# Output projection: new order and timing of the PSUM bank reads, operand sums prepared three slots ahead, and the weight-block sums moved later in the attention phase

A Trainium2 kernel in raw Bass, reviewed for correctness before it was run.

## The reference

~~~python
import math
import jax, jax.numpy as jnp
from jax import lax
import numpy as np
D_MODEL = 1024
BATCH = 1
SEQ = 1024
DEPTH = 1
N_META = 16
D_INNER = 2 * D_MODEL
D_ATTN = D_INNER // 4
D_CONV = D_INNER // 4
D_SSM = D_INNER // 2
ATTN_HEADS = 4
ATTN_QK_DIM = D_ATTN // (2 * ATTN_HEADS)
ATTN_V_DIM = 2 * ATTN_QK_DIM
SCONV_WIDTH = 3
SSM_HEAD_DIM = 64
SSM_HEADS = D_SSM // SSM_HEAD_DIM
SSM_GROUPS = 4
SSM_STATE = 128
SSM_CONV_WIDTH = 4
SSM_CONV_DIM = D_SSM + 2 * SSM_GROUPS * SSM_STATE
CHUNK = 128
N_PAD = CHUNK - N_META
NORM_EPS = 1e-5
MASK_VALUE = -1e30
IN_SPLIT_SIZES = (D_ATTN, D_ATTN, D_ATTN, D_ATTN,
                  D_CONV, D_CONV, D_CONV, D_CONV,
                  D_SSM, SSM_CONV_DIM, SSM_HEADS)
N_IN = sum(IN_SPLIT_SIZES)
IN_SPLIT_POINTS = tuple(int(s) for s in np.cumsum(IN_SPLIT_SIZES)[:-1])
kernel_name = "hybrid_diffattn_shortconv_ssd_meta"
def rmsnorm(x, w):
    xf = x.astype(jnp.float32)
    y = xf * lax.rsqrt(jnp.mean(xf * xf, axis=-1, keepdims=True) + NORM_EPS)
    return (y * w.astype(jnp.float32)).astype(x.dtype)
def gated_group_rmsnorm(y, z, w):
    u = (y.astype(jnp.float32) * jax.nn.silu(z.astype(jnp.float32)))
    shp = u.shape
    u = u.reshape(shp[:-1] + (SSM_GROUPS, shp[-1] // SSM_GROUPS))
    u = u * lax.rsqrt(jnp.mean(u * u, axis=-1, keepdims=True) + NORM_EPS)
    return (u.reshape(shp) * w.astype(jnp.float32)).astype(z.dtype)
def causal_dwconv(u, w):
    k, c = w.shape
    return lax.conv_general_dilated(
        u, w[:, None, :].astype(u.dtype), window_strides=(1,), padding=[(k - 1, 0)],
        dimension_numbers=('NWC', 'WIO', 'NWC'), feature_group_count=c)
def pad_front(a):
    return jnp.pad(a, [(0, 0), (N_PAD, 0)] + [(0, 0)] * (a.ndim - 2))
def diff_attention(q, k, v, lam):
    b, lp = q.shape[:2]
    nblk = lp // CHUNK
    scale = ATTN_QK_DIM ** -0.5
    kpos = jnp.arange(lp)
    qb = q.reshape(b, nblk, CHUNK, ATTN_HEADS, 2, ATTN_QK_DIM).swapaxes(0, 1)
    starts = jnp.arange(nblk) * CHUNK
    def one_block(args):
        qi, s0 = args
        qpos = s0 + jnp.arange(CHUNK)
        mask = (kpos[None, :] <= qpos[:, None]) & (kpos[None, :] >= N_PAD)
        s = jnp.einsum('bqhmd,bkhmd->bhmqk', qi, k).astype(jnp.float32) * scale
        p = jax.nn.softmax(jnp.where(mask, s, MASK_VALUE), axis=-1)
        a = p[:, :, 0] - lam * p[:, :, 1]
        return jnp.einsum('bhqk,bkhe->bqhe', a.astype(v.dtype), v)
    o = lax.map(one_block, (qb, starts))
    return o.swapaxes(0, 1).reshape(b, lp, ATTN_HEADS, ATTN_V_DIM)
def diff_attention_branch(q, k, v, lam_params, sub_norm_w, layer):
    b, l = q.shape[:2]
    lam_init = 0.8 - 0.6 * math.exp(-0.3 * layer)
    lp = lam_params.astype(jnp.float32)
    lam = jnp.exp(jnp.sum(lp[0] * lp[1])) - jnp.exp(jnp.sum(lp[2] * lp[3])) + lam_init
    q = pad_front(q.reshape(b, l, ATTN_HEADS, 2, ATTN_QK_DIM))
    k = pad_front(k.reshape(b, l, ATTN_HEADS, 2, ATTN_QK_DIM))
    v = pad_front(v.reshape(b, l, ATTN_HEADS, ATTN_V_DIM))
    o = diff_attention(q, k, v, lam)[:, N_PAD:]
    o = rmsnorm(o, sub_norm_w) * (1.0 - lam_init)
    return o.reshape(b, l, D_ATTN)
def short_conv_branch(gate_b, gate_c, hin, conv_w):
    return gate_b * causal_dwconv(gate_c * hin, conv_w)
def ssd_scan(x, dt, a, bm, cm):
    b, lp, nh, p = x.shape
    g, n = bm.shape[-2:]
    r = nh // g
    c = lp // CHUNK
    xc = (x.astype(jnp.float32) * dt[..., None]).reshape(b, c, CHUNK, g, r, p)
    bc = bm.astype(jnp.float32).reshape(b, c, CHUNK, g, n)
    cc = cm.astype(jnp.float32).reshape(b, c, CHUNK, g, n)
    adt = jnp.transpose((a * dt).reshape(b, c, CHUNK, g, r), (0, 1, 3, 4, 2))
    acum = jnp.cumsum(adt, axis=-1)
    causal = jnp.tril(jnp.ones((CHUNK, CHUNK), dtype=bool))
    seg = acum[..., :, None] - acum[..., None, :]
    lmat = jnp.exp(jnp.where(causal, seg, -jnp.inf))
    cb = jnp.einsum('bclgn,bcsgn->bcgls', cc, bc)
    y_diag = jnp.einsum('bcgls,bcgrls,bcsgrp->bclgrp', cb, lmat, xc)
    decay_s = jnp.exp(acum[..., -1:] - acum)
    states = jnp.einsum('bclgn,bcgrl,bclgrp->bcgrpn', bc, decay_s, xc)
    chunk_decay = jnp.exp(acum[..., -1])
    def step(carry, inp):
        st, dec = inp
        return carry * dec[..., None, None] + st, carry
    init = jnp.zeros((b, g, r, p, n), jnp.float32)
    _, prev = lax.scan(step, init, (states.swapaxes(0, 1), chunk_decay.swapaxes(0, 1)))
    prev = prev.swapaxes(0, 1)
    y_off = jnp.einsum('bclgn,bcgrpn,bcgrl->bclgrp', cc, prev, jnp.exp(acum))
    return (y_diag + y_off).reshape(b, lp, nh, p)
def ssd_branch(z, xbc, dt_raw, conv_w, conv_b, a_log, dt_bias, d_skip, norm_w):
    b, l = z.shape[:2]
    xbc = jax.nn.silu(causal_dwconv(xbc, conv_w) + conv_b.astype(xbc.dtype))
    xs, bm, cm = jnp.split(xbc, [D_SSM, D_SSM + SSM_GROUPS * SSM_STATE], axis=-1)
    xs = xs.reshape(b, l, SSM_HEADS, SSM_HEAD_DIM)
    bm = bm.reshape(b, l, SSM_GROUPS, SSM_STATE)
    cm = cm.reshape(b, l, SSM_GROUPS, SSM_STATE)
    dt = jax.nn.softplus(dt_raw.astype(jnp.float32) + dt_bias.astype(jnp.float32))
    a = -jnp.exp(a_log.astype(jnp.float32))
    y = ssd_scan(pad_front(xs), pad_front(dt), a, pad_front(bm), pad_front(cm))[:, N_PAD:]
    y = y + xs.astype(jnp.float32) * d_skip.astype(jnp.float32)[:, None]
    return gated_group_rmsnorm(y.reshape(b, l, D_SSM), z, norm_w)
def setup_inputs(seed: int = 0) -> dict:
    key = jax.random.key(seed)
    ks = jax.random.split(key, 16)
    nrm = jax.random.normal
    dt0 = jnp.exp(jax.random.uniform(ks[11], (DEPTH, SSM_HEADS), minval=math.log(1e-3), maxval=math.log(1e-1)))
    return {
        "x": nrm(ks[0], (BATCH, SEQ, D_MODEL), jnp.float32),
        "meta_tokens": nrm(ks[1], (N_META, D_MODEL), jnp.float32),
        "norm_w": 1.0 + 0.02 * nrm(ks[2], (DEPTH, D_MODEL), jnp.float32),
        "w_in": nrm(ks[3], (DEPTH, D_MODEL, N_IN), jnp.float32) * D_MODEL ** -0.5,
        "w_out": nrm(ks[4], (DEPTH, D_INNER, D_MODEL), jnp.float32) * D_INNER ** -0.5,
        "attn_lambda": 0.1 * nrm(ks[5], (DEPTH, 4, ATTN_QK_DIM), jnp.float32),
        "attn_norm_w": 1.0 + 0.02 * nrm(ks[6], (DEPTH, ATTN_V_DIM), jnp.float32),
        "sconv_w": nrm(ks[7], (DEPTH, SCONV_WIDTH, D_CONV), jnp.float32) * SCONV_WIDTH ** -0.5,
        "ssm_conv_w": nrm(ks[8], (DEPTH, SSM_CONV_WIDTH, SSM_CONV_DIM), jnp.float32) * SSM_CONV_WIDTH ** -0.5,
        "ssm_conv_b": 0.02 * nrm(ks[9], (DEPTH, SSM_CONV_DIM), jnp.float32),
        "ssm_a_log": jnp.log(jax.random.uniform(ks[10], (DEPTH, SSM_HEADS), minval=1.0, maxval=16.0)),
        "ssm_dt_bias": dt0 + jnp.log(-jnp.expm1(-dt0)),
        "ssm_d": 1.0 + 0.02 * nrm(ks[12], (DEPTH, SSM_HEADS), jnp.float32),
        "ssm_norm_w": 1.0 + 0.02 * nrm(ks[13], (DEPTH, D_SSM), jnp.float32),
        "final_norm_w": 1.0 + 0.02 * nrm(ks[14], (D_MODEL,), jnp.float32),
    }
def reference(x, meta_tokens, norm_w, w_in, w_out, attn_lambda, attn_norm_w, sconv_w,
              ssm_conv_w, ssm_conv_b, ssm_a_log, ssm_dt_bias, ssm_d, ssm_norm_w, final_norm_w):
    b = x.shape[0]
    meta = jnp.broadcast_to(meta_tokens.astype(x.dtype)[None], (b, N_META, D_MODEL))
    h = jnp.concatenate([meta, x], axis=1)
    for layer in range(DEPTH):
        u = rmsnorm(h, norm_w[layer])
        proj = jnp.einsum('bld,de->ble', u, w_in[layer])
        (q, k, v, g_attn, c_b, c_c, c_h, g_conv, z, xbc, dt) = jnp.split(proj, IN_SPLIT_POINTS, axis=-1)
        y_attn = diff_attention_branch(q, k, v, attn_lambda[layer], attn_norm_w[layer], layer) * jax.nn.silu(g_attn)
        y_conv = short_conv_branch(c_b, c_c, c_h, sconv_w[layer]) * jax.nn.silu(g_conv)
        y_ssm = ssd_branch(z, xbc, dt, ssm_conv_w[layer], ssm_conv_b[layer], ssm_a_log[layer],
                           ssm_dt_bias[layer], ssm_d[layer], ssm_norm_w[layer])
        y = jnp.concatenate([y_attn, y_conv, y_ssm], axis=-1)
        h = h + jnp.einsum('ble,ed->bld', y, w_out[layer])
    return rmsnorm(h, final_norm_w)[:, N_META:]
_drawn_inputs = setup_inputs
def setup_inputs(seed=0):
    import zlib
    import numpy as np
    out = dict(_drawn_inputs(seed))
    spreads = {}
    factors = {'norm_w': 2.699,
     'attn_lambda': 23.9,
     'attn_norm_w': 64.0,
     'ssm_conv_b': 29.152,
     'ssm_d': 64.0,
     'ssm_norm_w': 39.976,
     'final_norm_w': 8.251}
    for name, (base, spread) in spreads.items():
        noise = np.random.default_rng([zlib.crc32(name.encode()), seed]).standard_normal(out[name].shape)
        drawn = base * np.exp(spread * noise) if base else spread * noise
        out[name] = __import__('jax').numpy.asarray(drawn.astype(out[name].dtype))
    for name, factor in factors.items():
        out[name] = (out[name] * factor).astype(out[name].dtype)
    return out
~~~

## The kernel before

This version passed the check below.

Parts that the change does not touch are left out, as marked.

~~~python
import math
from contextlib import ExitStack
import numpy as np
import concourse.bass as bass
from concourse import mybir
F32 = mybir.dt.float32
F32R = mybir.dt.float32r
BF16 = mybir.dt.bfloat16
ALU = mybir.AluOpType
ACT = mybir.ActivationFunctionType
AX = mybir.AxisListType
P = 128
D = 1024
T = 1024
META = 16
L = META + T
PIECES = 3
PW = 348
LP = L
KD = D // P
HEADS = 4
QK = 64
QB = T // P
CH = QB + 1
SH = 16
R = SH // HEADS
HD = 64
GW = R * HD
OB = 4
XT = D // P
KO = 2 * D // P
HALF = D // 2
EPS = 1e-5
LAM_INIT = 0.8 - 0.6 * math.exp(-0.3 * 0)
MASK = -1e30
O_TOP = 2.0 ** 64
C_Q, C_K, C_V, C_G, C_CB, C_CC, C_CH, C_GC = (512 * n for n in range(8))
C_Z, C_XS, C_B, C_C, C_DT = 4096, 5120, 6144, 6656, 7168
TILES = [(C_Q, P), (C_K, P), (C_V, P), (C_XS, GW), (C_XS + P, GW), (C_B, P), (C_C, P), (C_G, P),
         (C_Z, GW), (C_Z + P, GW), (C_CB, P), (C_CC, P), (C_CH, P), (C_GC, P)]
NT = len(TILES)
(TQ, TK, TV, TXS0, TXS1, TB, TC, TG, TZ0, TZ1, TCB, TCC, TCH, TGC) = range(NT)
SHARED = (TZ1, TCB)
def pieces_of(t):
    if t in (TQ, TG, TCB, TGC):
        return [(META, META + T // 2), (META + T // 2, L)]
    if t in (TCC, TCH):
        w = (L - META + 2) // PIECES
        return [(META - 2 + w * n, META - 2 + w * (n + 1)) for n in range(PIECES)]
    if t == TC:
        return [(META - 4, 356), (356, 698), (698, L)]
    return [(PW * n, min(PW * (n + 1), L)) for n in range(PIECES)]
COLS = {t: pieces_of(t) for t in range(NT) if t not in (TZ0, TZ1)}
FIRST_OF, WHOSE = {}, {}
for _t in range(NT + 1):
    FIRST_OF[_t] = len(WHOSE) + (QB if _t > TZ1 else 0)
    for _n in range(len(COLS.get(_t, ()))):
        WHOSE[FIRST_OF[_t] + _n] = (_t, _n)
PZ = FIRST_OF[TZ0]
PPI = FIRST_OF[NT]
assert PZ % 2 == 0 and PPI % 2 == 0
NQ, NK, NG, NGC = (len(COLS[t]) for t in (TQ, TK, TG, TGC))
def first_piece(t):
    return FIRST_OF[t]
def tile_of(p):
    return WHOSE[p]
R_CW, R_CB, R_SW, R_SN, R_AN, R_END = 0, 64, 80, 92, 100, 101
SET1 = (0, 1, 2, 3, 4, 5, 6, 8)
SET2 = (9, 10, 11, 12, 13, 7, 14, 15)
KS = len(SET1)
(M_11, M_12, M_S2, M_S1, M_S3, M_S4, M_22) = range(7)
X_BANKS, Y_BANKS = (2, 3, 6, 5), (0, 1, 4, 7)
BANKS = (X_BANKS, Y_BANKS, X_BANKS, X_BANKS, Y_BANKS, X_BANKS, Y_BANKS)
BEGINS = (M_11, M_12, M_S3)
ADDED = ((0, 0), (0, 0), (1, 0), (1, 1), (1, 1), (0, 1), (1, 0))
JOINT = (0, 0, 2, 0, 0, 0, 3)
RING = 5
CHUNKS = 8
EARLY = 4
BLOCKS = ((0, 0), (1, 0), "T2", "T1", "T3", (1, 1), "T4")
SUMS = ("T1", "T2", "T3", "T4")
T_PAIRS = KS // HEADS
def half_pieces(tiles, d):
    units = [[] for _ in range(sum(len(COLS[t]) for t in tiles) * 2)]
    jobs = []
    n = 0
    for t in tiles:
        units[n] += [("load", t + 2, d), ("split", t + 1, d)]
        if t == TXS0:
            units[n].append(("params", 0, d))
        for tc in range(len(COLS[t])):
            p = first_piece(t) + tc
            units[n].append(("project", (p, 0), d))
            units[n + 1] += [("project", (p, 1), d), ("piece", p, d)]
            n += 2
        if TXS0 <= t <= TC:
            jobs += [(n, ("taps", (t, tap), d)) for tap in range(4)] + [(n, ("gate_taps", t, d))]
        if t == TCH:
            jobs += [(n, ("conv", part, d)) for part in range(4)]
        if t == TGC:
            jobs.append((n, ("conv", 4, d)))
    return units, jobs
FIRST = [first_piece(t) + tc for t, tc in ((TK, 0), (TQ, 0), (TK, 1), (TQ, 1), (TK, 2), (TV, 0), (TV, 1), (TV, 2))]
assert len(FIRST) == first_piece(TXS0)
def ahead():
    out = [("x_load", 0, 1), ("x_load", 1, 1), ("norm_load", 0, 1), ("x_load", 2, 1), ("x_load", 3, 1), ("load", 0, 1),
           ("x_load", 4, 1), ("load", 1, 1), ("w_dt_load", 0, 1)]
    out += [("x_load", a, 1) for a in range(5, CH)] + [("params_load", 0, 1)]
    for r in range(-3, CH):
# ... lines 110 to 112 left out
        out += [(name, arg, 1) for name, arg, at in BETWEEN if at == r]
    return out + [(name, arg, 1) for name, arg in BEHIND]
def piece(t, tc):
    p = first_piece(t) + tc
    return [("project", (p, 0)), ("project", (p, 1)), ("piece", p)]
PIPE = (("x_high", 0), ("x_square", 3), ("x_scale", 1), ("x_mean", 2), ("x_low", 0), ("x_power", 2), ("x_turn", 1))
BETWEEN = [("split", 0, 1), ("split_low", 0, 2), ("split", 1, 2), ("split_low", 1, 3), ("load", 2, 3), ("w_dt", 0, 3),
           ("project", (first_piece(TK), 0), 4), ("project", (first_piece(TK), 1), 5),
           ("project", (first_piece(TQ), 0), 6), ("project", (first_piece(TQ), 1), 7), ("dt_piece", 0, 7)]
BEHIND = [("piece", first_piece(TK)), ("dt_piece", 1), ("piece", first_piece(TQ)), ("dt_piece", 2), *piece(TK, 1)[:1], ("dt", 0), *piece(TK, 1)[1:],
          ("parameters", 0), ("lambda", 0), ("lambda_end", 0), *piece(TQ, 1)[:1], ("dt_end", 0), *piece(TQ, 1)[1:], ("lambda_out", 0), ("split", 2), ("load", 3),
          *piece(TK, 2)[:1], ("dt_cum", 0), ("dt_stat", 0), *piece(TK, 2)[1:], ("split", 3), ("load", 4), ("dt_row", 0), *piece(TV, 0), *piece(TV, 1), *piece(TV, 2)]
def schedule(last):
    out = []
    def add(name, arg=0, d=0):
        if not (last and d):
            out.append((name, arg, d))
    def emit(unit):
        for name, arg, d in unit:
            if name in ("load", "split"):
                add(name, arg % NT, d + arg // NT)
            else:
                add(name, arg, d)
    def filler(units, jobs, slots):
        state = [0, 0.0]
        def fill(weight=1.0):
            state[1] += weight
            while state[0] < len(units) and state[0] < len(units) * state[1] / slots - 1e-9:
                while jobs and jobs[0][0] <= state[0] - 7 and not (last and jobs[0][1][0] == "conv"):
                    emit([jobs.pop(0)[1]])
                emit(units[state[0]])
                state[0] += 1
        def spare(n):
            while n > 0 and jobs and jobs[0][0] <= state[0]:
                emit([jobs.pop(0)[1]])
                n -= 1
        return fill, spare
    units, jobs = half_pieces([TXS0, TXS1, TB, TC, TG], 0)
    fill, spare = filler(units, jobs, sum(ATT_FILL))
    def t_sums(s, at):
        a, n = divmod(3 * (s - 1) + at, 9)
        if s < 1 or a >= T_PAIRS:
            return
        if n == 0:
            add("t_load", a)
        elif 3 <= n < 7:
            add("t_sum", (a, n - 3))
        elif n == 8:
            add("t_store", a)
    for s in range(QB + 1):
        f = [ATT_FILL[s] * w for w in (ATT_SPLIT if s < QB else ATT_LAST)]
        if s < QB:
            add("scores", (s, 0))
        fill(f[0])
        t_sums(s, 0)
        if s < QB:
            spare(ATT_SPARE[0])
        if s == 0:
            add("turn_v")
        if s >= 1:
            add("turn", s - 1)
        if s == QB:
            add("split", TZ1)
            add("load", TCB)
            add("load", TCC)
            add("attn_out", 0)
        if s < QB:
            add("exp", (s, 0))
        fill(f[1])
        t_sums(s, 1)
        if s < QB:
            add("scores", (s, 1))
            add("exp", (s, 1))
        if s >= 1:
            add("values", s - 1)
        if s == 5:
            add("o_mean", 0)
        if s < QB:
            spare(ATT_SPARE[1])
# ... lines 192 to 231 left out
    for c in range(1, CH + 3):
# ... lines 233 to 244 left out
        fill(f[0])
        if not (last and c == CH):
            spare(SCAN_SPARE[0])
        if c - 1 < CH:
# ... lines 249 to 253 left out
        fill(f[1])
        if not (last and c == CH):
            spare(SCAN_SPARE[1])
        if 1 <= c - 2 < CH:
# ... lines 258 to 264 left out
    spare(9)
    return out
PAUSE = 4
ATT_SPLIT = (.2, .4, .4)
ATT_LAST = (1, 0, 0)
ATT_SPARE = (1, 0, 1)
SCAN_SPARE = (1, 1, 1)
SCAN_SPLIT = (.2, .6, .2)
ATT_FILL = (1.5, 1.5, 2, 1.75, 2.5, 2, 2.5, 2.5, 1.25)
SCAN_FILL = (1,) * 8 + (1.5, 1.5, 0)
LAST_FILL = (1,) * 9 + (0, 0)
BODY = schedule(False)
LAST = schedule(True)
AHEAD = ahead()
DVE_OWN = 76
# ... lines 280 to 292 left out
def tiles_of(end):
    return -(-(end - META) // P) + 1
def token_cols(c):
    return (0, META) if c == 0 else (META + P * (c - 1), META + P * c)
def build(nc, x, meta_tokens, norm_w, w_in, w_out, attn_lambda, attn_norm_w, sconv_w, ssm_conv_w,
          ssm_conv_b, ssm_a_log, ssm_dt_bias, ssm_d, ssm_norm_w, final_norm_w, out, y_dram, acum_dram):
# ... lines 299 to 302 left out
    with ExitStack() as ctx:
        def sb(name, shape, dt=F32):
            return ctx.enter_context(nc.sbuf_tensor(name, shape, dt))
        def sem(name):
            return ctx.enter_context(nc.semaphore(name))
# ... lines 308 to 316 left out
        def part(n):
            taken[0] += n
            return work[:, taken[0] - n:taken[0]]
        q_hi = [q_hl[:, 0, :], q_hl[:, 1, :]]
        q_lo = [q_hl[:, 2, :], q_hl[:, 3, :]]
# ... lines 322 to 377 left out
        t_dram = nc.dram_tensor("t_scratch", (len(SUMS) * KS * P, HALF), F32, kind="Internal").ap()
# ... lines 379 to 411 left out
        def few(n):
            used[0] += n
            assert used[0] <= 112
            return small[:, used[0] - n:used[0]]
        dg = few(R)
        ss = few(CH)
# ... lines 418 to 433 left out
        ps = ctx.enter_context(nc.psum_tensor("ps", [P, 8, 512], F32))
# ... lines 435 to 534 left out
        ya_in = [sem(f"ya_in{j}") for j in range(KS)]
        wc_in = [sem(f"wc_in{c}") for c in range(CHUNKS)]
        t_in = sem("t_in")
        t_ok = sem("t_ok")
        t_st = sem("t_st")
        s_ok = sem("s_ok")
        y_hi_ok = sem("y_hi_ok")
        wo_hi_ok = sem("wo_hi_ok")
        y_lo_ok = sem("y_lo_ok")
        wo_lo_ok = sem("wo_lo_ok")
        out_k = sem("out_k")
        x_res = [[sem(f"x_res{n}{m}") for m in range(2)] for n in range(2)]
        fin_in = sem("fin_in")
        out_bank = sem("out_bank")
        h_ok = sem("h_ok")
        f0_ok = sem("f0_ok")
        f_m0_ok = sem("f_m0_ok")
        hw_ok = sem("hw_ok")
        f_sq = sem("f_sq")
        f_ms_ok = sem("f_ms_ok")
        f_rs_ok = sem("f_rs_ok")
        f_ok = sem("f_ok")
        out_st = sem("out_st")
        dve_own = Chain(sem("dve_own"), DVE_OWN)
        pool_own = Chain(sem("pool_own"), 0)
        primed = [a_m_ok, convg_ok, a_t_ok, a_tr, attn_ok, conv_ok, exp_ok, g_ok, mix_ok, o_c_ok, o_ms_ok,
                  o_sq, piece_done, raw_free, s_done, scan_done, seg_ok, state_ok, v_tr,
                  x_free, xdd_ok, y_gated, y_tr, ys_ok, z_ms_ok,
                  *bank_free]
        primed_dma = [attn_st, convg_st, ssm_st]
        f_order = [(t, 0) for t in range(QB)] + [(t, 1) for t in range(QB)]
        def y_of(n):
            p, j = n // KS, n % KS
            if n < EARLY:
                return y_early[n]
            if p == M_S2:
                return s2[j]
            if p in (M_S1, M_S3, M_S4):
                return s_tmp[j % 4]
            k_set, half = {M_11: (0, 0), M_12: (1, 0), M_22: (1, 1)}[p]
            return y_sets[k_set][:, j, half * HALF:(half + 1) * HALF]
        def w_of(n):
            p, j = n // KS, n % KS
            return chunks[n % CHUNKS]
        block = ctx.enter_context(nc.Block())
        @block.sync
        def _(eng):
            x_tiles = x_rows.rearrange("(t p) d -> p t d", p=P)
            def load_y(k_set, j, half, dst=None):
                k = (SET1, SET2)[k_set][j]
                cols = slice(half * HALF, (half + 1) * HALF)
                if dst is None:
                    dst = y_sets[k_set][:, j, cols]
                eng.dma_start(dst, y_dram[k * P:(k + 1) * P, cols]).then_inc(ya_in[j], 16)
            def load_w(n):
                p, j = n // KS, n % KS
                if n >= CHUNKS:
                    eng.wait_ge(wo_lo_ok, n - CHUNKS + 1)
                if BLOCKS[p] in SUMS:
                    row = (SUMS.index(BLOCKS[p]) * KS + j) * P
                    src = t_dram[row:row + P, :]
                else:
                    k_set, half = BLOCKS[p]
# ... lines 598 to 600 left out
            def iteration(i, steps):
                for step, a, d in steps:
# ... lines 603 to 639 left out
                    elif step == "decay":
                        eng.wait_ge(seg_ok, it * QB + max(a - 2, 0) + 1)
                        if a == 1:
                            eng.wait_ge(acum_st, 16)
                            eng.wait_ge(t_st, 64 * T_PAIRS * (it + 1))
                        eng.dma_start(acum_b[:, a % 2, :, :],
                                      acum_dram[bass.ds(it * R, R), a * P:(a + 1) * P].partition_broadcast(P)).then_inc(acum_in[a % 2], 16)
# ... lines 647 to 665 left out
                    elif step == "t_load":
                        j = it * T_PAIRS + a
                        eng.wait_ge(v_tr, it + 2)
                        eng.wait_ge(seg_ok, it * QB + 1)
# ... lines 670 to 674 left out
                    elif step == "t_store":
                        j = it * T_PAIRS + a
                        eng.wait_ge(t_ok, 4 * j + 4)
                        for m, name in enumerate(SUMS):
# ... lines 679 to 687 left out
            def load_x(n, m):
                eng.dma_start(h_res[:, 4 * n:4 * n + 4, m * HALF:(m + 1) * HALF],
                              x_tiles[:, 4 * n:4 * n + 4, m * HALF:(m + 1) * HALF]).then_inc(x_res[n][m], 16)
            load_x(0, 0)
            for j in range(KS):
# ... lines 693 to 700 left out
            for j in range(KS):
# ... lines 702 to 704 left out
                if j < EARLY:
                    load_y(0, j, 0)
                load_w(M_S2 * KS + j)
            load_x(1, 0)
            eng.wait_ge(convg_st, 16 * HEADS + 16)
            eng.dma_start(w_fin, final_norm_w.partition_broadcast(P)).then_inc(fin_in, 16)
            for n in range(M_S1 * KS, 7 * KS):
                if n % KS == 4 and n // KS in (M_S1, M_S3):
                    load_x(*ADDED[M_S1 if n // KS == M_S1 else M_S4])
                load_w(n)
            for t in range(QB):
# ... lines 716 to 720 left out
        def _(eng):
# ... lines 722 to 739 left out
            def power(n, to, of, rows_=P, w=1):
                return eng.tensor_tensor(to[0:rows_, n:n + w], of[0:rows_, n:n + w], m_half[0:rows_, 0:w], ALU.pow)
            def iteration(i, steps):
                for step, a, d in steps:
                    it = i + d
                    if step == "split_low" or step == "split" and not (steps is AHEAD and a < 2):
                        eng.wait_ge(w_hi_ok, it * NT + a + 1)
                        ks = slice(KD // 2 if a in SHARED or step == "split_low" else 0, KD)
                        eng.tensor_tensor(w_lo[:, a % 2, ks, :], w_raw[:, a % 2, ks, :],
                                          w_hi[:, a % 2, ks, :].bitcast(F32), ALU.subtract).then_inc(w_lo_ok, 1)
# ... lines 750 to 773 left out
                    elif step == "t_sum":
                        a, m = a
                        j = it * T_PAIRS + a
                        name = SUMS[m]
                        x, y = ((t_buf["T1"], t_buf["T3"]), (t_buf["T2"], t_buf["T1"]), (t_buf["T2"], t_buf["T3"]), (t_buf["T4"], t_buf["T2"]))[m]
# ... lines 779 to 791 left out
        def _(eng):
# ... lines 793 to 799 left out
            def high_y(n):
                p, j = n // KS, n % KS
                if p == M_11:
                    eng.wait_ge(ya_in[j], 16)
                elif p == M_12:
                    eng.wait_ge(ya_in[j], 32)
                elif p < M_22:
                    eng.wait_ge(s_ok, (p - M_S2) * KS + j + 1)
                eng.copy(ring[n % RING][0], y_of(n)).then_inc(y_hi_ok, 1)
            def high_w(n):
                eng.wait_ge(wc_in[n % CHUNKS], 16 * (n // CHUNKS + 1))
                eng.copy(ring[n % RING][2], w_of(n)).then_inc(wo_hi_ok, 1)
            def iteration(i, steps):
                for step, a, d in steps:
                    it = i + d
                    if step == "split":
                        b = a % 2
                        free = it * PPI + {0: -NGC, 1: 0, TCB: PZ + QB, TCC: PZ + QB}.get(a, first_piece(max(a - 1, 0)))
                        if steps is AHEAD and a == TV:
                            free = FIRST.index(first_piece(TQ) + NQ - 1) + 1
                        eng.wait_ge(w_in_ok[b], it * (16 * NT // 2) + 16 * (a // 2 + 1))
                        if a >= 2 or steps is not AHEAD:
                            eng.wait_ge(piece_done, free + 1)
                        if a in SHARED:
# ... lines 824 to 855 left out
                    elif step == "piece":
                        t, tc = tile_of(a)
                        ca, cb = COLS[t][tc]
                        cols = slice(ca, cb)
                        o = FIRST.index(a) if steps is AHEAD else a
                        src = pb[o % 2][:, 0:cb - ca]
                        if t != TCH:
# ... lines 863 to 875 left out
                        elif t == TV:
                            eng.wait_ge(v_tr, it + 1)
                            if it > 0:
                                eng.wait_ge(t_st, 64 * T_PAIRS * it)
                            eng.copy(v_t[:, cols], src).then_inc(bank_free[o % 2], 1)
                        elif t == TCB:
# ... lines 882 to 914 left out
                    elif step == "turn":
# ... lines 916 to 918 left out
                        eng.copy(a_meta[0:META, :], o_ps[0:META, 0:P]).then_inc(a_m_ok, 1)
                    elif step == "values":
                        eng.wait_ge(o_c_ok, it * QB + a + 2)
                        eng.wait_ge(o_ms_ok, it * 2 + 1)
# ... lines 923 to 927 left out
                    elif step == "z":
                        p = PZ + a - 1
                        eng.wait_ge(piece_done, it * PPI + p + 2)
                        eng.activation(th_piece[:, p % 2, 0:GW], pb[p % 2][:, 0:GW], ACT.Tanh, scale=0.5).then_inc(zth_ok, 1)
                    elif step == "norm":
                        n = it * QB + a
                        eng.wait_ge(y_gated, n + 1)
                        eng.wait_ge(z_ms_ok, n)
                        eng.activation(th_tile[:, 0:GW], y_n[:, a % 2, :], ACT.Square, accum_out=z_ss[:, a % 2:a % 2 + 1]).then_inc(z_sq, 1)
                        eng.wait_ge(z_rs_ok, n)
                        eng.activation(y_n[:, a % 2, :], y_n[:, a % 2, :], ACT.Copy, scale=z_rs[:, a % 2:a % 2 + 1]).then_inc(y_n_ok, 1)
                    elif step == "ssm_out":
                        n = it * QB + a
                        eng.wait_ge(y_tr, n + 1)
                        if a == 1:
                            eng.wait_ge(ssm_st, it * 32 + 16)
                        for t in range(2):
                            ins = eng.activation(ys[:, t, (a - 1) * P:a * P], yt_ps[:, t * P:(t + 1) * P], ACT.Copy, scale=par_sn[:, t:t + 1])
                        ins.then_inc(ys_ok, 1)
                    elif step == "out_slot":
                        if a >= 3:
                            eng.wait_ge(piece_done, HEADS * PPI + 1)
                        slot_free(a)
                        high_y(a)
                        high_w(a)
            iteration(-1, AHEAD)
            for i in range(0, HEADS - 1):
                iteration(i, BODY)
            iteration(HEADS - 1, LAST)
            def square(t, second):
                at = slice(0, HALF) if (t < 4) != second else slice(HALF, D)
                eng.wait_ge(h_ok, 4 * (((1, 5), (4, 6))[t // 4][second]) + t % 4 + 1)
                count = f_order.index((t, second))
                if count > 0:
                    eng.wait_ge(f_sq, count)
                n = QB * second + t
                eng.activation(th_tile[:, 0:HALF], h_res[:, t, at], ACT.Square, accum_out=f_ss[:, n:n + 1]).then_inc(f_sq, 1)
            def finish(t):
                at = slice(0, HALF) if t < 4 else slice(HALF, D)
                eng.wait_ge(f_rs_ok, t + 1)
                eng.wait_ge(hw_ok, t + 1)
                eng.activation(h_res[:, t, at], h_res[:, t, at], ACT.Copy, scale=f_rs[:, t:t + 1]).then_inc(f0_ok, 1)
            for n in range(5, 7 * KS):
                if n // KS == M_S2:
                    slot_free(n)
                    high_w(n)
                    high_y(n)
                else:
                    slot_free(n)
                    high_y(n)
                    high_w(n)
                if n == M_S1 * KS + 4:
                    for t in range(4):
                        square(t, 0)
                if n == M_22 * KS + 2:
                    for t in range(4, QB):
                        square(t, 0)
            for t in range(QB):
                square(t, 1)
                if t > 0:
                    finish(t - 1)
            finish(QB - 1)
        @block.vector
        def _(eng):
            own = dve_own
            own(eng, eng.memset(raw[:, 0:3], 0.0))
            own(eng, eng.memset(conv_u[:, 0:2], 0.0))
            eng.memset(q_lo[0][QK:P, :].bitcast(F32), 0.0)
            own(eng, eng.memset(q_lo[1][0:QK, :].bitcast(F32), 0.0))
            eng.memset(dt_rows[:, META:P], 0.0)
            eng.wait_ge(consts, 8)
            own(eng, eng.tensor_copy(ident_b[:, :], ident[:, :]))
            def low_y(n):
                at = ring[n % RING]
                eng.wait_ge(y_hi_ok, n + 1)
                eng.tensor_tensor(at[1], y_of(n), at[0].bitcast(F32), ALU.subtract).then_inc(y_lo_ok, 1)
            def low_w(n):
                at = ring[n % RING]
                eng.wait_ge(wo_hi_ok, n + 1)
                eng.tensor_tensor(at[3], w_of(n), at[2].bitcast(F32), ALU.subtract).then_inc(wo_lo_ok, 1)
            def iteration(i, steps):
                for step, a, d in steps:
                    it = i + d
# ... lines 1011 to 1093 left out
                    elif step == "split" and a in SHARED:
                        ks = slice(0, KD // 2)
                        eng.wait_ge(w_half_ok, it * len(SHARED) + SHARED.index(a) + 1)
                        eng.tensor_tensor(w_lo[:, a % 2, ks, :], w_raw[:, a % 2, ks, :],
                                          w_hi[:, a % 2, ks, :].bitcast(F32), ALU.subtract).then_inc(w_lo2_ok, 1)
# ... lines 1099 to 1115 left out
                    elif step == "piece":
                        t, tc = tile_of(a)
                        ca, cb = COLS[t][tc]
                        cols = slice(ca, cb)
                        o = FIRST.index(a) if steps is AHEAD else a
                        src = pb[o % 2][:, 0:cb - ca]
                        done = bank_free[o % 2]
# ... lines 1123 to 1185 left out
                    elif step == "turn":
                        nb = min(a + 1, 4)
                        eng.wait_ge(a_tr, it * QB + a + 2)
                        eng.tensor_copy(a_t[:, 0:nb, :], t_ps[0][:, 0:nb * P]).then_inc(a_t_ok, 1)
                    elif step == "values":
                        b = a % 2
                        eng.wait_ge(o_done, it * QB + a + 1)
# ... lines 1193 to 1282 left out
                        eng.tensor_scalar(z_ms[:, a % 2:a % 2 + 1], z_ss[:, a % 2:a % 2 + 1], 0.25 / GW, EPS, ALU.mult, ALU.add).then_inc(z_ms_ok, 1)
            iteration(-1, AHEAD)
            for i in range(0, HEADS - 1):
                own.begin(i)
                iteration(i, BODY)
                own.end()
            own.begin(HEADS - 1)
            iteration(HEADS - 1, LAST)
            own.end()
            def sums(n):
                p, j = n // KS, n % KS
                a11, a21 = y_sets[0][:, j, 0:HALF], y_sets[0][:, j, HALF:T]
                a12, a22 = y_sets[1][:, j, 0:HALF], y_sets[1][:, j, HALF:T]
                if p == M_S2:
                    if j == 0:
                        eng.wait_ge(ssm_st, 32 * HEADS + 16)
                        eng.wait_ge(scan_done, HEADS * CH + 1)
                    eng.wait_ge(ya_in[j], 64 + (16 if j < EARLY else 0))
                    own(eng, eng.tensor_tensor(s_tmp[j % 4], a21, a22, ALU.add))
                    eng.tensor_tensor(s2[j], s_tmp[j % 4], a11, ALU.subtract).then_inc(s_ok, 1)
                elif p == M_S1:
                    eng.tensor_tensor(s_tmp[j % 4], a21, a22, ALU.add).then_inc(s_ok, 1)
                elif p in (M_S3, M_S4):
                    eng.wait_ge(s_ok, j + 1)
                    eng.tensor_tensor(s_tmp[j % 4], a22 if p == M_S3 else a12, s2[j], ALU.subtract).then_inc(s_ok, 1)
            def add_bank(p, t):
                eng.wait_ge(out_bank, 4 * p + t + 1)
                n, m = ADDED[p]
                h = h_res[:, 4 * n + t, m * HALF:(m + 1) * HALF]
                for q in range(p):
                    if ADDED[q] == ADDED[p]:
                        eng.wait_ge(h_ok, 4 * q + t + 1)
                eng.tensor_tensor(h, ps[:, BANKS[p][t], :], h, ALU.add).then_inc(h_ok, 1)
            def first_half(t):
                at = slice(0, HALF) if t < 4 else slice(HALF, D)
                eng.wait_ge(f_sq, f_order.index((t, 0)) + 1)
                eng.tensor_scalar(f_m0[:, t:t + 1], f_ss[:, t:t + 1], 1.0 / D, EPS, ALU.mult, ALU.add).then_inc(f_m0_ok, 1)
                eng.tensor_tensor(h_res[:, t, at], h_res[:, t, at], w_fin[:, at], ALU.mult).then_inc(hw_ok, 1)
            def mean(t):
                eng.wait_ge(f_sq, f_order.index((t, 1)) + 1)
                eng.wait_ge(f_m0_ok, t + 1)
                eng.scalar_tensor_tensor(f_ms[:, t:t + 1], f_ss[:, QB + t:QB + t + 1], 1.0 / D, f_m0[:, t:t + 1], ALU.mult, ALU.add).then_inc(f_ms_ok, 1)
            def finish(t):
                at = slice(HALF, D) if t < 4 else slice(0, HALF)
                eng.wait_ge(f_rs_ok, t + 1)
                eng.scalar_tensor_tensor(h_res[:, t, at], h_res[:, t, at], f_rs[:, t:t + 1], w_fin[:, at], ALU.mult, ALU.mult).then_inc(f_ok, 1)
            for n in range(5, 7 * KS):
                p, j = n // KS, n % KS
                if p >= M_S2 and j == 0:
                    sums(n)
                if p >= M_S2 and j + 1 < KS:
                    sums(n + 1)
                low_y(n)
                low_w(n)
                if p >= M_12 and j == (2 if p == M_S1 else 4):
                    if p == M_12:
                        eng.wait_ge(x_res[0][0], 16)
                    elif p == M_S1:
                        eng.wait_ge(x_res[1][0], 16)
                    elif p == M_S3:
                        eng.wait_ge(x_res[1][1], 16)
                    elif p == M_22:
                        eng.wait_ge(x_res[0][1], 16)
                    for t in range(4):
                        add_bank(p - 1, t)
                if (p, j) == (M_S3, 6):
                    eng.wait_ge(fin_in, 16)
                    for t in range(4):
                        first_half(t)
                if (p, j) == (M_22, 7):
                    for t in range(4, QB):
                        first_half(t)
            for t in range(QB):
                if t >= 4:
                    add_bank(M_22, t - 4)
                mean(t)
                if t > 0:
                    finish(t - 1)
            finish(QB - 1)
        @block.tensor
        def _(eng):
            def turn(dst, src, n=P):
                return eng.transpose(dst, src, ident[0:n, 0:n])
            eng.sem_inc(w_lo_ok, 2)
            for guard in primed:
                eng.sem_inc(guard, 1)
            eng.sem_inc(raw_free, 1)
            for guard in primed_dma:
                eng.sem_inc(guard, 16)
            eng.wait_ge(consts, 8)
            def project(dst, m, cols, wh, wl, ks=range(KD)):
                terms = [(wh, u_hi), (wh, u_lo), (wl, u_hi)]
                for k in ks:
                    for n, (w, u) in enumerate(terms):
                        ins = eng.matmul(dst, w[:, k, 0:m], u[:, k, cols], start=(k == 0 and n == 0), stop=(k == KD - 1 and n == 2))
                return ins
            def multiply(n, t, begins, ends):
                hi_y, lo_y, hi_w, lo_w = ring[n % RING]
                at = slice(t * P, (t + 1) * P)
                terms = [(hi_y, hi_w), (hi_y, lo_w), (lo_y, hi_w)]
                for m, (y, w) in enumerate(terms):
                    ins = eng.matmul(ps[:, BANKS[n // KS][t], :], y[:, at], w, start=(begins and m == 0),
                                     stop=(ends and m == 2), skip_group_check=True)
                return ins
            def slot_ready(n):
                eng.wait_ge(y_lo_ok, n + 1)
                eng.wait_ge(wo_lo_ok, n + 1)
            def out_slot(n):
                p, j = n // KS, n % KS
                slot_ready(n)
                for t in range(4):
                    if j == 0 and p >= M_S2:
                        q = max(q for q in range(p) if BANKS[q] == BANKS[p])
                        eng.wait_ge(h_ok, 4 * q + t + 1)
                    ins = multiply(n, t, j == 0 and p in BEGINS, j == KS - 1)
                    if j == KS - 1:
                        ins.then_inc(out_bank, 1)
                return ins
            def out_slots(first, last):
                for n in range(first, last):
                    p, j = n // KS, n % KS
                    joint = JOINT[p]
                    if j < KS - joint:
                        ins = out_slot(n)
                        if j < KS - 1:
                            ins.then_inc(out_k, 1)
                    elif j == KS - 1:
                        for m in range(n - joint + 1, n + 1):
                            slot_ready(m)
                        for t in range(4):
                            for m in range(n - joint + 1, n + 1):
                                ins = multiply(m, t, False, m == n)
                            ins.then_inc(out_bank, 1)
            def iteration(i, steps):
                for step, a, d in steps:
                    it = i + d
                    if step == "project":
                        p, h = a
                        t, tc = tile_of(p)
                        ca, cb = COLS[t][tc]
                        if (tc, h) == (0, 0):
                            if t in SHARED:
                                eng.wait_ge(w_lo2_ok, it * len(SHARED) + SHARED.index(t) + 1)
                            else:
                                eng.wait_ge(w_lo_ok, it * NT + t + 3)
# ... lines 1428 to 1431 left out
                        if steps is AHEAD and h == 0:
                            eng.wait_ge(u_lo_ok, tiles_of(cb))
                        o = FIRST.index(p) if steps is AHEAD else p
                        if h == 0:
                            eng.wait_ge(bank_free[o % 2], it * (PPI // 2) + o // 2 + 1)
# ... lines 1437 to 1493 left out
                    elif step == "scores":
# ... lines 1495 to 1505 left out
                        for at in range(0, nk, 512):
                            end = min(at + 512, nk)
                            masked = end > diag
                            eng.matmul(s_ps[:, at:end], q_hi[m][:, qs], k_st[m][:, at:end], start=True, stop=False)
                            ins = eng.matmul(s_ps[:, at:end], q_lo[m][:, qs], k_st[m][:, at:end], start=False, stop=not masked)
                            if masked:
                                a0 = max(at, diag)
                                ins = eng.matmul(s_ps[:, a0:end], ident_b[:, :], mask_b[:, a0 - diag:end - diag], start=False, stop=True)
                        ins.then_inc(s_done, 1)
                    elif step == "turn":
# ... lines 1516 to 1524 left out
                        turn(o_ps[0:META, 0:P], prob[0][:, 0:META]).then_inc(a_tr, 1)
                    elif step == "values":
                        eng.wait_ge(a_t_ok, it * QB + a + 2)
                        eng.wait_ge(a_m_ok, it * QB + a + 2)
# ... lines 1529 to 1551 left out
                    elif step == "z":
                        p = PZ + a - 1
                        ca, cb = token_cols(a)
                        if a == 1:
                            eng.wait_ge(w_lo_ok, it * NT + TZ0 + 3)
                            eng.wait_ge(w_lo2_ok, it * len(SHARED) + SHARED.index(TZ1) + 1)
                        eng.wait_ge(bank_free[p % 2], it * (PPI // 2) + p // 2 + 1)
                        terms = [(u_hi, w_hi), (u_hi, w_lo), (u_lo, w_hi)]
# ... lines 1560 to 1603 left out
_INS = ["x", "meta_tokens", "norm_w", "w_in", "w_out", "attn_lambda", "attn_norm_w", "sconv_w", "ssm_conv_w",
        "ssm_conv_b", "ssm_a_log", "ssm_dt_bias", "ssm_d", "ssm_norm_w", "final_norm_w"]
def kernel(**inputs):
# ... lines 1607 to 1610 left out
    for name in _INS:
        a = np.ascontiguousarray(inputs[name])
        arrays[f"in_{name}"] = a
        args.append(nc.dram_tensor(f"in_{name}", a.shape, mybir.dt.from_np(a.dtype), kind="ExternalInput").ap())
    args.append(nc.dram_tensor("out_0", (1, T, D), F32, kind="ExternalOutput").ap())
    args.append(nc.dram_tensor("y_scratch", (2 * D, T), F32, kind="Internal").ap())
    args.append(nc.dram_tensor("acum_scratch", (SH, CH * P), F32, kind="Internal").ap())
    build(nc, *args)
    r = run_bass_kernel_spmd(nc, [arrays], core_ids=[0])
    return r.results[0]["out_0"]
~~~

## The change

The seven-product output projection keeps its banks and products. A table `READS` now fixes when the vector engine adds each finished bank into `h_res`, and the product `M_12`, whose banks are not needed again until `M_S3`, is read later. The operand sums are formed three slots before use, so the scalar engine does not wait for them. The w_out block sums start at attention step 3 and take eight sub-steps per row block instead of nine. A helper `added(p, t)` turns the new read order into `h_ok` counts.

~~~diff
--- before.py
+++ after.py
@@ -73,8 +73,9 @@
 BANKS = (X_BANKS, Y_BANKS, X_BANKS, X_BANKS, Y_BANKS, X_BANKS, Y_BANKS)
 BEGINS = (M_11, M_12, M_S3)
 ADDED = ((0, 0), (0, 0), (1, 0), (1, 1), (1, 1), (0, 1), (1, 0))
 JOINT = (0, 0, 2, 0, 0, 0, 3)
+READS = {(M_12, 4): M_11, (M_S1, 2): M_S2, (M_S1, 6): M_12, (M_S3, 4): M_S1, (M_S4, 4): M_S3, (M_22, 4): M_S4}
 RING = 5
 CHUNKS = 8
 EARLY = 4
 BLOCKS = ((0, 0), (1, 0), "T2", "T1", "T3", (1, 1), "T4")
@@ -149,16 +150,16 @@
         return fill, spare
     units, jobs = half_pieces([TXS0, TXS1, TB, TC, TG], 0)
     fill, spare = filler(units, jobs, sum(ATT_FILL))
     def t_sums(s, at):
-        a, n = divmod(3 * (s - 1) + at, 9)
-        if s < 1 or a >= T_PAIRS:
+        a, n = divmod(3 * (s - 3) + at, 8)
+        if s < 3 or a >= T_PAIRS:
             return
         if n == 0:
             add("t_load", a)
         elif 3 <= n < 7:
             add("t_sum", (a, n - 3))
-        elif n == 8:
+        elif n == 7:
             add("t_store", a)
     for s in range(QB + 1):
         f = [ATT_FILL[s] * w for w in (ATT_SPLIT if s < QB else ATT_LAST)]
         if s < QB:
@@ -562,8 +563,10 @@
                   x_free, xdd_ok, y_gated, y_tr, ys_ok, z_ms_ok,
                   *bank_free]
         primed_dma = [attn_st, convg_st, ssm_st]
         f_order = [(t, 0) for t in range(QB)] + [(t, 1) for t in range(QB)]
+        def added(p, t):
+            return 4 * (list(READS.values()) + [M_22]).index(p) + t + 1
         def y_of(n):
             p, j = n // KS, n % KS
             if n < EARLY:
                 return y_early[n]
@@ -955,9 +958,9 @@
                 iteration(i, BODY)
             iteration(HEADS - 1, LAST)
             def square(t, second):
                 at = slice(0, HALF) if (t < 4) != second else slice(HALF, D)
-                eng.wait_ge(h_ok, 4 * (((1, 5), (4, 6))[t // 4][second]) + t % 4 + 1)
+                eng.wait_ge(h_ok, added(((M_12, M_S4), (M_S3, M_22))[t // 4][second], t % 4))
                 count = f_order.index((t, second))
                 if count > 0:
                     eng.wait_ge(f_sq, count)
                 n = QB * second + t
@@ -975,9 +978,9 @@
                 else:
                     slot_free(n)
                     high_y(n)
                     high_w(n)
-                if n == M_S1 * KS + 4:
+                if n == M_S3 * KS + 2:
                     for t in range(4):
                         square(t, 0)
                 if n == M_22 * KS + 2:
                     for t in range(4, QB):
@@ -1310,9 +1313,9 @@
                 n, m = ADDED[p]
                 h = h_res[:, 4 * n + t, m * HALF:(m + 1) * HALF]
                 for q in range(p):
                     if ADDED[q] == ADDED[p]:
-                        eng.wait_ge(h_ok, 4 * q + t + 1)
+                        eng.wait_ge(h_ok, added(q, t))
                 eng.tensor_tensor(h, ps[:, BANKS[p][t], :], h, ALU.add).then_inc(h_ok, 1)
             def first_half(t):
                 at = slice(0, HALF) if t < 4 else slice(HALF, D)
                 eng.wait_ge(f_sq, f_order.index((t, 0)) + 1)
@@ -1327,25 +1330,18 @@
                 eng.wait_ge(f_rs_ok, t + 1)
                 eng.scalar_tensor_tensor(h_res[:, t, at], h_res[:, t, at], f_rs[:, t:t + 1], w_fin[:, at], ALU.mult, ALU.mult).then_inc(f_ok, 1)
             for n in range(5, 7 * KS):
                 p, j = n // KS, n % KS
-                if p >= M_S2 and j == 0:
-                    sums(n)
-                if p >= M_S2 and j + 1 < KS:
-                    sums(n + 1)
+                if M_S2 <= (n + 3) // KS < M_22:
+                    sums(n + 3)
                 low_y(n)
                 low_w(n)
-                if p >= M_12 and j == (2 if p == M_S1 else 4):
-                    if p == M_12:
-                        eng.wait_ge(x_res[0][0], 16)
-                    elif p == M_S1:
-                        eng.wait_ge(x_res[1][0], 16)
-                    elif p == M_S3:
-                        eng.wait_ge(x_res[1][1], 16)
-                    elif p == M_22:
-                        eng.wait_ge(x_res[0][1], 16)
+                if (p, j) in READS:
+                    q = READS[p, j]
+                    if ADDED[q] not in [ADDED[r] for r in range(q)]:
+                        eng.wait_ge(x_res[ADDED[q][0]][ADDED[q][1]], 16)
                     for t in range(4):
-                        add_bank(p - 1, t)
+                        add_bank(q, t)
                 if (p, j) == (M_S3, 6):
                     eng.wait_ge(fin_in, 16)
                     for t in range(4):
                         first_half(t)
@@ -1392,9 +1388,9 @@
                 slot_ready(n)
                 for t in range(4):
                     if j == 0 and p >= M_S2:
                         q = max(q for q in range(p) if BANKS[q] == BANKS[p])
-                        eng.wait_ge(h_ok, 4 * q + t + 1)
+                        eng.wait_ge(h_ok, added(q, t))
                     ins = multiply(n, t, j == 0 and p in BEGINS, j == KS - 1)
                     if j == KS - 1:
                         ins.then_inc(out_bank, 1)
                 return ins
~~~

## The check

The check is the build for the chip, then a run in the instruction-level simulator with its race detector on. The run must end, and the outputs must be finite and agree with the reference within bounds. The ways it can end:

A. it passes
B. a data race: two accesses to the same memory (SBUF, PSUM or DRAM) that nothing orders, a PSUM bank conflict among them
C. a semaphore race: a wait that different increments can meet, or an increment or clear that is not ordered with a wait and can change what the wait sees
D. deadlock or hang: instructions wait on each other for ever, whether the build finds the cycle, the simulator stops, or the run times out
E. NaN or inf turns up in an output or on the way
F. wrong values: finite, but they differ from the reference by more than the check allows
G. a read of memory that was never written or still holds another tile's data, or an access out of bounds
H. the build refuses the kernel: no space, an operand or instruction that the hardware rules do not allow, or a check of the builder such as low-precision accumulation
I. the chip stops the program with an error

## The review, before the run

**Order of the bank reads.** `READS.values()` gives M_11, M_S2, M_12, M_S1, M_S3, M_S4, and M_22 follows. The slots 12, 26, 30, 36, 44, 52 and the tail loop meet in that order. `added` therefore yields bases 0, 4, 8, 12, 16, 20, 24, matching the order of increments on `h_ok`.

**PSUM reuse.**
- Slot 24 (M_S1 on X) waits for `added(M_S2, t)` = 5+t, raised at vector slot 26.
- Slot 32 (M_S3 on Y) waits for 9+t, raised at vector slot 30. M_12 stays untouched in Y until then, because M_S2 and M_S1 use X.
- Slot 40 waits for M_S1 (slot 36), and slot 48 for M_S3 (slot 44).
- `add_bank` waits for `out_bank, 4 * p + t + 1`. For the late M_12 read that count has already passed, with the tensor engine as its only source.

**Circular waits in the output loop.** With `RING = 5`, vector slot 26 needs only tensor slot 21. Slots 22 and 23, done jointly, need low parts the vector has already issued. Vector slot 30 needs tensor slot 25, which the reads at slot 26 release. The scalar squares now follow slot 34 and need the slot-30 reads. `first_half` at slot 38 needs those squares. No cycle.

**h_res.** The `x_res` test selects the first product into each quadrant: M_11, M_S2, M_S1, M_S4. The second additions wait for `added(q, t)`. The squares wait on M_12, M_S4, M_S3 and M_22, the last additions to their quadrants.

**Sums three slots ahead.** `sums(n + 3)` covers 16 to 47 once each, so the `s_ok` counts still fit `high_y`.
- It writes `s_tmp[(n + 3) % 4]`, the buffer of slot n-1. `low_y(n - 1)` comes earlier on the vector engine and waited for `y_hi_ok` ≥ n, so the scalar read is over. Four buffers are exactly enough.
- The vector's own read-then-write relies on program order, as before. The older write is ordered through `s_ok` and `y_hi_ok`, or by `own`.
- `s2[j]` is guarded by `s_ok, j + 1`.

**First sums at slot 13 instead of 16.** The waits on `ssm_st`, `scan_done` and `ya_in[j]` move with them. The last scan stores do not need vector slot 13. The loads for j follow `load_w(15 + j)`, which needs low_w(7+j); the vector has finished low_w(12+j). The lines around those loads are hidden, but a wait on slot 8+j would also be met.

**Weight-block sums.** `3 * (s - 3) + at` modulo 8, two row blocks, gives indices 0 to 15. The last sum falls at s=7, at=2, and the last store at s=8, at=0, a call made for s = QB too. So all four sums of each row block and both stores are emitted per head, also in `LAST`. The second t_load comes at s=5, at=2, after the first store at s=5, at=1.

The visible guards (`v_tr`, `seg_ok`, `t_st`) indicate that `t_buf` shares space with `v_t` and `acum_b`. The `TV` piece of the next head waits for `t_st` and belongs to the later half.

**Least trusted place.** On sync, the decay step with a=1 waits for `t_st, 64 * T_PAIRS * (it + 1)`. The last store used to be issued at s=6, at=2 and now comes at s=8, at=0 on the same queue. If the hidden schedule emits that decay at the end of step 6 or 7, sync waits for a store behind it and hangs. The visible part of step 8 has no decay before the store. Decay feeds the scan loop, which starts afterwards, and shortening the cycle to eight ends the work right at that boundary. That points to a safe order without proving it.

**Numerics.** Each quadrant gets the same additions in the same relative order.

Chances: A 76, B 6, C 3, D 10, E 1, F 2, G 1, H 1, I 0.
Forecast: A

## The result

The version failed with a data race.

~~~text
RaceCondition: Single-core race (core 0)
WRITE(ys) without proper synchronization with prior op READ(ys) which is DVE instruction #1188, but this WRITE is only synchronized with DVE instructions through #1178.
Prior Instruction I-5425 : DVE TensorTensor wait:S[y_hi_ok]>=25 out=[dt.float32r@w_lo_set+512:[[2048, 128], [1, 512]]] in=[dt.float32@ys_set:[[2048, 128], [1, 512]], dt.float32@w_lo_set:[[2048, 128], [1, 512]]] op=AluOpType.subtract  update:S[y_lo_ok]++1
Current Instruction I-5428 : DVE TensorTensor out=[dt.float32@ys_set:[[2048, 128], [1, 512]]] in=[dt.float32@u_hi_set+4608:[[8320, 128], [1, 512]], dt.float32@u_lo_set+4608:[[8320, 128], [1, 512]]] op=AluOpType.add  update:S[s_ok]++1
~~~

## The repair

A later version passed the same check. Against the failing version:

~~~diff
--- before.py
+++ after.py
@@ -69,18 +69,19 @@
 SET2 = (9, 10, 11, 12, 13, 7, 14, 15)
 KS = len(SET1)
 (M_11, M_12, M_S2, M_S1, M_S3, M_S4, M_22) = range(7)
 X_BANKS, Y_BANKS = (2, 3, 6, 5), (0, 1, 4, 7)
 BANKS = (X_BANKS, Y_BANKS, X_BANKS, X_BANKS, Y_BANKS, X_BANKS, Y_BANKS)
 BEGINS = (M_11, M_12, M_S3)
 ADDED = ((0, 0), (0, 0), (1, 0), (1, 1), (1, 1), (0, 1), (1, 0))
 JOINT = (0, 0, 2, 0, 0, 0, 3)
 READS = {(M_12, 4): M_11, (M_S1, 2): M_S2, (M_S1, 6): M_12, (M_S3, 4): M_S1, (M_S4, 4): M_S3, (M_22, 4): M_S4}
+S_AHEAD = 2
 RING = 5
 CHUNKS = 8
 EARLY = 4
 BLOCKS = ((0, 0), (1, 0), "T2", "T1", "T3", (1, 1), "T4")
 SUMS = ("T1", "T2", "T3", "T4")
 T_PAIRS = KS // HEADS
 def half_pieces(tiles, d):
     units = [[] for _ in range(sum(len(COLS[t]) for t in tiles) * 2)]
     jobs = []
@@ -1298,21 +1299,23 @@
                 a12, a22 = y_sets[1][:, j, 0:HALF], y_sets[1][:, j, HALF:T]
                 if p == M_S2:
                     if j == 0:
                         eng.wait_ge(ssm_st, 32 * HEADS + 16)
                         eng.wait_ge(scan_done, HEADS * CH + 1)
                     eng.wait_ge(ya_in[j], 64 + (16 if j < EARLY else 0))
                     own(eng, eng.tensor_tensor(s_tmp[j % 4], a21, a22, ALU.add))
                     eng.tensor_tensor(s2[j], s_tmp[j % 4], a11, ALU.subtract).then_inc(s_ok, 1)
                 elif p == M_S1:
+                    eng.wait_ge(s_ok, j + 5) if j < 4 else eng.wait_ge(y_lo_ok, n - 3)
                     eng.tensor_tensor(s_tmp[j % 4], a21, a22, ALU.add).then_inc(s_ok, 1)
                 elif p in (M_S3, M_S4):
                     eng.wait_ge(s_ok, j + 1)
+                    eng.wait_ge(y_lo_ok, n - 3)
                     eng.tensor_tensor(s_tmp[j % 4], a22 if p == M_S3 else a12, s2[j], ALU.subtract).then_inc(s_ok, 1)
             def add_bank(p, t):
                 eng.wait_ge(out_bank, 4 * p + t + 1)
                 n, m = ADDED[p]
                 h = h_res[:, 4 * n + t, m * HALF:(m + 1) * HALF]
                 for q in range(p):
                     if ADDED[q] == ADDED[p]:
                         eng.wait_ge(h_ok, added(q, t))
                 eng.tensor_tensor(h, ps[:, BANKS[p][t], :], h, ALU.add).then_inc(h_ok, 1)
@@ -1325,20 +1328,20 @@
                 eng.wait_ge(f_sq, f_order.index((t, 1)) + 1)
                 eng.wait_ge(f_m0_ok, t + 1)
                 eng.scalar_tensor_tensor(f_ms[:, t:t + 1], f_ss[:, QB + t:QB + t + 1], 1.0 / D, f_m0[:, t:t + 1], ALU.mult, ALU.add).then_inc(f_ms_ok, 1)
             def finish(t):
                 at = slice(HALF, D) if t < 4 else slice(0, HALF)
                 eng.wait_ge(f_rs_ok, t + 1)
                 eng.scalar_tensor_tensor(h_res[:, t, at], h_res[:, t, at], f_rs[:, t:t + 1], w_fin[:, at], ALU.mult, ALU.mult).then_inc(f_ok, 1)
             for n in range(5, 7 * KS):
                 p, j = n // KS, n % KS
-                if M_S2 <= (n + 3) // KS < M_22:
-                    sums(n + 3)
+                if M_S2 <= (n + S_AHEAD) // KS < M_22:
+                    sums(n + S_AHEAD)
                 low_y(n)
                 low_w(n)
                 if (p, j) in READS:
                     q = READS[p, j]
                     if ADDED[q] not in [ADDED[r] for r in range(q)]:
                         eng.wait_ge(x_res[ADDED[q][0]][ADDED[q][1]], 16)
                     for t in range(4):
                         add_bank(q, t)
                 if (p, j) == (M_S3, 6):
~~~

## Which parts matter

Each of these was run through the same check:

- only the part of the repair at lines 78 to 78 (from `RING = 5`) of the failing version: failed with a data race, as before
- only the part of the repair at lines 1307 to 1307 (from `eng.tensor_tensor(s_tmp[j % 4], a21, a22, ALU.add).then_inc(s_ok, 1)`) of the failing version: failed with a data race, as before
- only the part of the repair at lines 1310 to 1310 (from `eng.tensor_tensor(s_tmp[j % 4], a22 if p == M_S3 else a12, s2[j], ALU.`) of the failing version: failed with a data race, as before
- the repair without its part at lines 1307 to 1307 (from `eng.tensor_tensor(s_tmp[j % 4], a21, a22, ALU.add).then_inc(s_ok, 1)`) of the failing version: failed with a data race, as before
- the repair without its part at lines 1310 to 1310 (from `eng.tensor_tensor(s_tmp[j % 4], a22 if p == M_S3 else a12, s2[j], ALU.`) of the failing version: failed with a data race, as before
- the repair without its part at lines 1334 to 1335 (from `if M_S2 <= (n + 3) // KS < M_22:`) of the failing version: passed the check

## Why

**The two instructions.** The prior read waits for `y_hi_ok` ≥ 25. `low_y(n)` waits for `n + 1`, so it is `low_y(24)`, and it reads `y_of(24)`, which is `s_tmp[0]` (M_S1, j=0). The current write adds two inputs at offset 4608 = 4·1024 + 512 and raises `s_ok`. That is the M_S1 sum `a21 + a22` for j=4, so `sums(28)`, which also writes `s_tmp[0]`. Under `sums(n + 3)` it is issued at loop trip n=25, one trip after the read.

**Why nothing orders them.** Both run on the vector engine, and the detector does not accept program order as an order. The write has no wait of its own: the M_S1 branch holds only the `tensor_tensor`. The latest point the engine has proved about itself here comes through the scalar engine. `low_y(24)` waited for `high_y(24)`, which waited for `s_ok` ≥ (3−2)·8 + 0 + 1 = 9, the increment of `sums(24)`. With the sums three slots ahead, `sums(24)` was issued at trip 21.

Counting vector instructions from there:
- trip 21: `sums(24)`, `low_y(21)`, `low_w(21)`
- trip 22: `sums(25)`, `low_y(22)`, `low_w(22)`
- trip 23: `sums(26)`, `low_y(23)`, `low_w(23)`
- trip 24: `sums(27)`, `low_y(24)`

That places `low_y(24)` ten after `sums(24)`, exactly the distance from #1178 to #1188 in the message.

**Why the earlier code passed.** There `sums(n + 1)` at trip n overwrote the buffer read by `low_y(n - 3)`. Before it, `low_y(n - 1)` had proved `sums(n - 1)` complete, issued at trip n−2 (at trip n−1 for j=0), after that read. With a lead of A slots, the read to cover is at trip n+A−4. The proof reaches back to `sums(n - 1)` at trip n−1−A, so to low parts of trip n−2−A. This holds only for A ≤ 1. Moving the sums earlier brings the overwritten read nearer and the proof further back.

`sums(24)` to `sums(27)` do not race, because the last readers of those buffers are the subtractions of `sums(20)` to `sums(23)`, which the same chain proves. `sums(28)` is the first write that meets a `low_y` read. In M_S3 and M_S4 the wait `eng.wait_ge(s_ok, j + 1)` reaches no later than the write of `s2[j]`, in `sums(16 + j)`.

**The repair.** `eng.wait_ge(y_lo_ok, n - 3)` inside `sums(n)` waits for the increment of `low_y(n - 4)`, the last reader of `s_tmp[j % 4]`. It is a real wait on the reader's completion, so it cures the missing order and does not merely quiet the checker. It is needed in both branches:
- the M_S1 part alone fails, and the repair without it fails
- the M_S3/M_S4 part alone fails, and the repair without it fails

The change to `S_AHEAD` is not part of the cure. The repair that keeps `sums(n + 3)` passed, and by the arithmetic above a lead of 2 is still more than the old chain can cover. The definition `S_AHEAD = 2` alone is unused and failed.

For M_S1 with j < 4 the repair waits `s_ok, j + 5` instead. By the chain above, that order already existed; no run removes this half alone (not run).

`READS`, `added`, the moved squares and the `t_sums` spacing are untouched by the repair and have nothing to do with the race.

**Not settled.** `slot_free` and `Chain` are left out. That the earlier version was ordered by exactly this chain is deduced from the code and its pass.

## On a chip

Probably only the checker objects: the VectorE queue is strict FIFO, and `low_w(24)` runs between the read and the overwrite. The Trainium skill's page "VectorE: DVE Perf Modes" measures stale data for a same-engine read after a write, which one intervening op removes. It does not measure a write after a read, so harm is neither shown nor excluded.

## The review in hindsight

The review found the exact reuse: "It writes `s_tmp[(n + 3) % 4]`, the buffer of slot n-1." It then closed the case with "The vector's own read-then-write relies on program order, as before."

Two things were assumed there. One is that program order on one engine counts as an order. The visible code argues otherwise, at least for a read after a write: `sums` waits on the vector's own `s_ok`, `add_bank` on its own `h_ok`, and `mean` on its own `f_m0_ok`. The other is that the order was program order "as before". In the earlier code the `s_ok` to `y_hi_ok` chain reached past the read.

The review used that very chain for the older write but did not ask which trip it reached. At n=25 it ends at `sums(24)`, issued at trip 21, while the read is at trip 24. "Four buffers are exactly enough" was right for the scalar read, which `y_hi_ok` orders; for the vector's own read it rested on program order.

The clearing of the `h_ok` counts, the bank reuse and the `t_store` order agrees with the repaired version, which keeps those lines and passes.

## What to carry to other kernels

When a producer is moved further ahead in a ring of fixed depth, recompute for each reuse which reader is overwritten and which semaphore wait proves that reader finished, including a reader on the same engine. An order borrowed from a chain through another engine can vanish, because a longer lead moves the proved point back while the overwritten read comes nearer. In every branch that writes the buffer, check that some wait, directly or through a chain, or an explicit drain proves that the reader finished, and that a reader on the same engine is issued before that wait, or the wait hangs; here fixing one branch left the race in the other.
